# A change to a kernel

A Trainium2 kernel in raw Bass. Each change is traced through the code before it is run; then its result is given, and at the end why.

## The inputs

From the reference program:

~~~python
D_MODEL = 1024
BATCH = 1
SEQ = 256
DEPTH = 1
RET_HEADS = 4
RET_QK_DIM = 128
RET_V_DIM = 256
RET_CHUNK = 128
RET_QK_W = RET_HEADS * RET_QK_DIM
RET_V_W = RET_HEADS * RET_V_DIM
NA_HEADS = 8
NA_HEAD_DIM = 64
NA_W = NA_HEADS * NA_HEAD_DIM
GRID_W = 64
NA_WIN_ROWS = 8
NA_WIN_COLS = 16
NA_Q_BLOCK_COLS = 16
NA_K_BLOCK_COLS = 32
NA_REL_ROWS = 2 * NA_WIN_ROWS - 1
NA_REL_COLS = 2 * NA_WIN_COLS - 1
D_FF = 2816
RMS_EPS = 1e-6
ROPE_BASE = 10000.0
NEG_INF = -1e30
MIX_SPLITS = (RET_QK_W, RET_QK_W, RET_V_W, RET_V_W, NA_W, NA_W, NA_W, D_MODEL, D_MODEL)
MIX_IN_W = sum(MIX_SPLITS)
DEPTH_2 = 2
N_MIXERS = 2
N_A = (DEPTH_2 + 1) // 2
N_B = DEPTH_2 // 2
WIDTH = 3 * D_MODEL // 2
LRU_HEADS = 12
LRU_BLOCK = WIDTH // LRU_HEADS
CONV_A = 4
CONV_B = 3
LRU_C = 8.0
NORM_EPS = 1e-6
_drawn_inputs = setup_inputs
def setup_inputs(seed=0):
    out = dict(first_inputs(seed))
    for name, value in second_inputs(seed + 1).items():
        if name != "x":
            out[name + "_2"] = value
    return out
def setup_inputs(seed=0):
    import zlib
    import numpy as np
    out = dict(_drawn_inputs(seed))
    spreads = {}
    factors = {'na_rel_bias': 8.0,
     'ffn2_post_norm': 3.031,
     'norm_g_2': 3.491,
     'a_conv_b_2': 3.123,
     'a_gate_b_2': 8.0,
     'final_g_2': 2.836}
    for name, (base, spread) in spreads.items():
        noise = np.random.default_rng([zlib.crc32(name.encode()), seed]).standard_normal(out[name].shape)
        drawn = base * np.exp(spread * noise) if base else spread * noise
        out[name] = __import__('jax').numpy.asarray(drawn.astype(out[name].dtype))
    for name, factor in factors.items():
        out[name] = (out[name] * factor).astype(out[name].dtype)
    return out
~~~

## The kernel

This version passes the check below. Parts that the changes do not touch are left out, as marked.

~~~python
from contextlib import ExitStack
import numpy as np
import concourse.bass as bass
from concourse import mybir
F32 = mybir.dt.float32
F32R = mybir.dt.float32r
ALU = mybir.AluOpType
ACT = mybir.ActivationFunctionType
P = 128
S = 256
T = S // P
DM = 1024
KD = DM // P
FF = 2816
W2 = 1536
CH = W2 // P
RH, RQ, RV = 4, 128, 256
# ... lines 18 to 29 left out
UNIT = 512
GROUP = 4 * UNIT
RING = 6
STAGES = [("f1_in", 22), ("f1_out", 11), ("mix_in", 26), ("na_out", 2), ("ret_out", 4), ("mix_out", 4),
          ("f2_in", 22), ("f2_out", 11), ("a_in", 12), ("a_out", 6), ("b_in", 24), ("b_out", 6)]
NG = sum(n for _, n in STAGES)
FIRST_GROUP = {name: sum(n for _, n in STAGES[:i]) for i, (name, _) in enumerate(STAGES)}
GROUPS = dict(STAGES)
ACC_READERS = {"f1_in": "V" * 11, "f1_out": "V", "mix_in": "AVVVVVVVVAAAA", "na_out": "V", "mix_out": "V",
               "f2_in": "V" * 11, "f2_out": "V", "a_in": "AA", "a_out": "V", "b_in": "V" * 2, "b_out": "V"}
ACC_ORDER = "".join(ACC_READERS.values())
# ... lines 41 to 51 stand in the diff
TILES_BEFORE = {"f1_in": 0, "f2_in": TILES}
TURNS = (TILES + 1) // 2
QUADS = P // 32
MOVES = QUADS * QUADS
A_STRAIGHT, A_PAIRS = 4, 8
B_STRAIGHT, B_PAIRS = 4, 20
RELEASE = []
for _name, _n in STAGES:
    for _g in range(_n):
        if _name == "a_in" and _g >= A_STRAIGHT:
            RELEASE.append(("pair", _g - A_STRAIGHT + 1))
        elif _name == "b_in" and _g >= B_STRAIGHT:
# ... lines 64 to 75 left out
NEXT_GROUP = [FIRST_GROUP[name] for name in ("f1_in", "mix_in", "f2_in", "a_in", "b_in")] + [NG]
# ... lines 77 to 83 left out
def build(nc, first_in, weights, x_turned_in, x_in, gain0_in, gains, rot_in, colmask_in, dist_in, decay_in, lam_in, bias_in, gate_w_in,
          gate_b_in, conv_a_in, conv_ab_in, conv_b_in, out):
    with ExitStack() as ctx:
        base = nc.sbuf_base + (-nc.sbuf_base) % 32
        cursor = [base]
        def at(name, shape, dt, offset):
            return nc.alloc_sbuf_tensor_at(name, shape, dt, offset=offset)
# ... lines 91 to 96 left out
        def sem(name):
            return ctx.enter_context(nc.semaphore(name))
# ... lines 99 to 101 left out
        xT = sb("xT", [P, KD, 2, S], F32R)
# ... lines 103 to 108 left out
        gain0 = sb("gain0", [P, KD])
# ... lines 110 to 115 left out
        logit = sb("logit", [P, 2 * RH + CH])
        ls = [sb(f"ls{i}", [P, 2 * RH + CH]) for i in range(5)]
# ... lines 118 to 129 left out
        ret_sumsq = sb("ret_sumsq", [P, T, RH])
        ret_std = sb("ret_std", [P, T, RH])
        ret_rstd = sb("ret_rstd", [P, T, RH])
# ... lines 133 to 135 left out
        area = cursor[0] + (base - cursor[0]) % 1024
# ... lines 137 to 141 left out
        x_turned = at("x_turned", [P, KD // 2, 2, S], F32, temp_at)
# ... lines 143 to 146 left out
        turned = at("turned", [P, 2, 4, T, QUADS, 32], F32, area + 51200)
        hT_raw = at("hT_raw", [P, FF // P, T, QUADS, 32], F32, area + 22528)
        warm = at("warm", [P, P + 256], F32, area + 63488)
        nqT = at("nqT", [P, UNITS, P], F32, area)
        nkT = at("nkT", [P, NH // 2, S], F32, area + 8192)
# ... lines 152 to 159 stand in the diff
        ynaT_hi = at("ynaT_hi", [P, NH // 2, S], F32R, area + 12288)
        ynaT_lo = at("ynaT_lo", [P, NH // 2, S], F32R, temp_at + 4096)
        decay = at("decay", [P, RH, T, S], F32, area + 32768)
        decay_lo = at("decay_lo", [P, RH, T, S], F32R, area + 32768)
# ... lines 164 to 167 left out
        y_ret = at("y_ret", [P, T, RH * RV], F32, area + 40960)
        nv_b = [at(f"nv_b{b}", [P, NH * ND], F32, place)
                for b, place in enumerate((area + 49152, area + 51200, area + 64512, temp_at + 2048))]
        stage = at("stage", [P, T, 512], F32, area + 53248)
# ... lines 172 to 195 left out
        acc = ctx.enter_context(nc.psum_tensor("acc", [P, T, 2, UNIT], F32))
        aux = ctx.enter_context(nc.psum_tensor("aux", [P, 4, UNIT], F32))
# ... lines 198 to 212 left out
        bank_full = sem("bank_full")
        bank_hi = sem("bank_hi")
        bank_free = sem("bank_free")
        consts_in = sem("consts_in")
        x_landed = [sem(f"x_landed{t}") for t in range(T)]
        turned_landed = [sem(f"turned_landed{j}") for j in range(KD // 2)]
# ... lines 219 to 245 left out
        rot_done = sem("rot_done")
# ... lines 247 to 252 left out
        nv_spread = sem("nv_spread")
        nqk_copied = sem("nqk_copied")
        o_full = sem("o_full")
        y_hi = sem("y_hi")
        y_taken = sem("y_taken")
# ... lines 258 to 263 stand in the diff
        conv_head = sem("conv_head")
        g_full = sem("g_full")
        g_taken = sem("g_taken")
        iu_ready = sem("iu_ready")
        et_ready = sem("et_ready")
# ... lines 269 to 303 left out
        def _(sp):
# ... lines 305 to 320 left out
            for j in range(2, KD // 2):
                load_turned(j)
            for g in range(1, 3):
                for half, done in enumerate((part_landed[g - 1], landed[g])):
                    part = slice(half * GROUP // 2, (half + 1) * GROUP // 2)
                    sp.dma_start(raw[:, g, part], weights[g - 1][:, part]).then_inc(done, 16)
# ... lines 327 to 337 left out
            for h in range(2):
                sp.wait_ge(xn_ready, 2 * 2 * 5 + h + 1)
                part = slice(h * DM // 2, (h + 1) * DM // 2)
# ... lines 341 to 345 left out
        def _(pool):
# ... lines 347 to 360 left out
            for dst, src in ((colmask, colmask_in), (conv_a, conv_a_in), (conv_ab, conv_ab_in),
                             (conv_b, conv_b_in), (gate_b, gate_b_in), (rot, rot_in)):
                pool.dma_start(dst[:], src).then_inc(consts_in, 16)
            pool.dma_start(logit[:, 0:2 * RH], decay_in.partition_broadcast(P)).then_inc(consts_in, 16)
            pool.dma_start(logit[:, 2 * RH:], lam_in).then_inc(consts_in, 16)
# ... lines 366 to 371 left out
            def move_tiles(before):
                for p in range(TURNS):
                    chunks = 4 * p, min(4 * p + 4, FF // P)
                    n = chunks[1] - chunks[0]
                    pool.wait_ge(tile_turned, before + chunks[1] // 2)
                    for i in range(QUADS):
                        for q in range(QUADS):
                            quad = slice(32 * q, 32 * q + 32)
                            pool.dma_start(hT_raw[quad, chunks[0]:chunks[1], :, i, :].rearrange("p c t b -> p (c t) b"),
# ... lines 381 to 384 left out
            move_tiles(0)
            pool.wait_ge(bank_full, FIRST_FILL["t1"] + 4)
            pool.dma_start(dist[:], dist_in).then_inc(dist_in_s, 16)
            g.memset(nqT[64:128, :, 0:64], 0.0).then_inc(pad_set, 1)
# ... lines 389 to 394 stand in the diff
                    pool.wait_ge(consts_in, 16 * 8)
                if s >= 2:
                    pool.wait_ge(s_reduced, s - 1)
                g.tensor_tensor(bias_m[:, s % 2], bias_raw[:, s % 2],
# ... lines 399 to 402 left out
            mask_bias(1)
            for n in range(2 * T):
                t = n % T
                pool.wait_ge(acc_free_dve[t], ACC_ORDER[:FIRST_ACC["mix_in"] + (2, 5)[n // T]].count("V"))
# ... lines 407 to 416 stand in the diff
            pool.wait_ge(x_ready, 2 * 2 + 1)
            pool.dma_start(gate_w[:], gate_w_in).then_inc(gate_w_in_s, 16)
            pool.wait_ge(xn_ready, 16)
            load_gains(4, None, 7)
            def input_gates(chunks):
                for ch in chunks:
# ... lines 423 to 429 left out
        def _(act):
# ... lines 431 to 433 left out
            def round_group(g):
                act.wait_ge(landed[g % RING], 16 * (g // RING + 1))
                a.activation(w_hi[:, g % RING], raw[:, g % RING], ACT.Copy).then_inc(hi_done, 1)
# ... lines 437 to 440 left out
            def take_hi(stage_name, n, dst, bank, source=None, scale=1.0):
                act.wait_ge(bank_full, FIRST_FILL[stage_name] + n + 1)
                a.activation(dst, source if source is not None else aux[:, bank], ACT.Copy, scale=scale)\
                    .then_inc(bank_hi, 1)
            def norm(n, post, factor, stage_name):
# ... lines 446 to 462 left out
                def parts(t):
                    if n == 5:
                        return
                    for h in range(2):
                        take_hi(f"t{n}", 2 * t + h, xT_hi[:, 4 * h:4 * h + 4, t * P:(t + 1) * P], 2 * t + h,
                                source=aux[:, 2 * t + h].rearrange("p (c q) -> p c q", c=4))
# ... lines 469 to 483 left out
            def opening():
# ... lines 485 to 496 left out
                def round_unit(j):
                    act.wait_ge(unit_landed[j], 16)
                    part = slice(j * UNIT, (j + 1) * UNIT)
                    a.activation(w_hi[:, 0, part], raw[:, 0, part], ACT.Copy).then_inc(unit_hi, 1)
                def round_half(g, half):
                    part = slice(half * GROUP // 2, (half + 1) * GROUP // 2)
                    act.wait_ge(part_landed[g - 1] if g and half == 0 else landed[g], 16)
                    a.activation(w_hi[:, g, part], raw[:, g, part], ACT.Copy)\
# ... lines 505 to 524 left out
            def swiglu(which, normed):
# ... lines 526 to 539 left out
                def hidden_hi(j):
                    p = j // 2
                    act.wait_ge(tiles_moved[p % 2], 16 * MOVES * (before // TILES * TURNS // 2 + p // 2 + 1))
                    a.activation(hT_hi[:, 2 * j:2 * j + 2, :], hT_raw[:, 2 * j:2 * j + 2].rearrange("p c t i b -> p c (t i b)"),
                                 ACT.Copy).then_inc(tile_hi, 1)
# ... lines 545 to 585 left out
            def pair_hi(p):
# ... lines 587 to 589 left out
                for e in range(2):
                    i = a.activation(ynaT_hi[64 * e:64 * e + 64, p, :], aux[64 * e:64 * e + 64, 3, e * S:(e + 1) * S],
                                     ACT.Copy)
                i.then_inc(y_hi, 1)
            def ret_squares(h):
                act.wait_ge(bank_full, FIRST_FILL["rp"] + h + 1)
                for t in range(T):
                    i = a.activation(rot_b[:, t, 0:RV], aux[:, 0, t * RV:(t + 1) * RV], ACT.Square,
# ... lines 598 to 603 left out
            for c in range(13):
                for t in range(T):
# ... lines 606 to 608 left out
                    source = acc[:, t, par]
                    act.wait_ge(acc_full[t], c0 + c + 1)
                    if c == 0:
                        act_frees(t, a.activation(nv[:, t], source, ACT.Copy))
                    elif c in (2, 3):
                        for half in range(2):
                            a.activation(nqk_part[:, t, half], acc[:, t, half, S:2 * S], ACT.Copy,
                                         scale=ND ** -0.5 if c == 3 else 1.0).then_inc(nqk_copied, 1)
                    elif c in (5, 6):
                        a.activation(rv_hi[:, t, (c - 5) * 512:(c - 4) * 512], source, ACT.Copy).then_inc(rv_hi_done, 1)
                    elif c in (7, 8):
                        i = a.activation(y_ret[:, t, (c - 7) * 512:(c - 6) * 512], source, ACT.Tanh, scale=0.5)
                        i.then_inc(gate_ready[t], 1)
                    elif c >= 9:
                        dst, col = (m_ret, c - 9) if c < 11 else (m_na, c - 11)
                        act_frees(t, a.activation(dst[:, t, col * 512:(col + 1) * 512], source, ACT.Tanh, scale=0.5))
                    if 3 <= slot < 3 + RH:
# ... lines 626 to 633 left out
                    if 13 <= slot < 13 + RH:
                        h = slot - 13
                        act.wait_ge(bank_free, FIRST_FILL["rs"] + h + 1)
                        a.activation(decay_hi[h][:], decay[:, h], ACT.Copy).then_inc(decay_hi_done, 1)
                    if 18 <= slot < 22:
                        ret_squares(slot - 18)
# ... lines 640 to 651 stand in the diff
                    take_hi("merged", 2 * t + h, xT_hi[:, 4 * h:4 * h + 4, t * P:(t + 1) * P], 2 * t + h,
                            source=aux[:, 2 * t + h].rearrange("p (c q) -> p c q", c=4), scale=0.5)
                if t == 0:
                    round_to(FIRST_GROUP["mix_out"] + 4)
# ... lines 656 to 659 left out
            g0, c0, f0 = FIRST_GROUP["a_in"], FIRST_ACC["a_in"], FIRST_FILL["a_in"]
            def conv_start(f):
                if f < A_STRAIGHT:
                    act.wait_ge(bank_full, f0 + f + 1)
                else:
                    act.wait_ge(pair_full, f - A_STRAIGHT + 1)
                source = aux[:, f % 2] if f < A_STRAIGHT else pair_bank(f - A_STRAIGHT)
                for k in range(2):
                    ch = 2 * f + k
                    a.activation(u[:, ch], source[:, k * S:(k + 1) * S], ACT.Identity,
                                 bias=conv_ab[:, ch:ch + 1], scale=conv_a[:, ch, 3:4]).then_inc(conv_head, 1)
            def gates_of(ch):
                act.wait_ge(g_full, ch + 1)
                for k in range(2):
                    i = a.activation(ri[:, ch, k], aux[:, 2 + ch % 2, k * S:(k + 1) * S],
# ... lines 675 to 682 left out
            def gated_hi(n):
                act.wait_ge(yg_ready, n + 1)
                a.activation(yT_hi[:, 2 * n:2 * n + 2, :], yg[n].rearrange("p (c q) -> p c q", c=2), ACT.Copy)\
# ... lines 686 to 690 left out
            def stage_columns(c, t):
                act.wait_ge(acc_full[t], c0 + c + 1)
                act_frees(t, a.activation(a_stage[c][:, t], acc[:, t, c], ACT.Copy))
# ... lines 694 to 750 left out
            round_to(FIRST_GROUP["b_in"] + 1)
            load_sqrt()
            norm(*NORMS[4])
            g0, c0, f0 = FIRST_GROUP["b_in"], FIRST_ACC["b_in"], FIRST_FILL["b_in"]
            prods0 = ACC_ORDER[:c0].count("V")
            def b_gates(j, par, t):
# ... lines 757 to 759 left out
                a.activation(b_gate[:, t, P:2 * P], acc[:, t, par, 3 * P:4 * P], ACT.Copy).then_inc(gate_ready[t], 1)
            def b_hi(j, par):
                act.wait_ge(b_y_ready, 1 + j)
                dst = yT_hi[:, j, :] if isinstance(j, int) else yT_hi[:, bass.ds(j, 1), :].rearrange("p a q -> p (a q)")
                a.activation(dst, b_y[:, par], ACT.Copy).then_inc(bank_hi, 1)
            def b_second_parts(n):
                for half in range(2):
                    act.wait_ge(b_half_full, 2 * n + half + 1)
                    a.activation(b_parts[:, n % 2, half], acc[:, n % 2, half, S:2 * S], ACT.Copy)\
# ... lines 769 to 813 left out
        def _(dve):
# ... lines 815 to 817 left out
            def low_group(g, slot):
                dve.wait_ge(hi_done, g + 1)
                v.tensor_tensor(w_lo[:, slot], raw[:, slot], w_hi[:, slot].bitcast(F32), ALU.subtract)\
# ... lines 821 to 825 left out
            def low_half(g, half):
                assert split[0] == g
                slot, part = g % RING, slice(half * GROUP // 2, (half + 1) * GROUP // 2)
# ... lines 829 to 832 left out
                i = v.tensor_tensor(w_lo[:, slot, part], raw[:, slot, part], w_hi[:, slot, part].bitcast(F32),
                                    ALU.subtract)
# ... lines 835 to 839 left out
            def take_lo(stage_name, q, dst, hi, source, scale=None):
                dve.wait_ge(bank_hi, FIRST_SPLIT[stage_name] + q + 1)
                if scale is None:
                    i = v.tensor_tensor(dst, source, hi.bitcast(F32), ALU.subtract)
                else:
                    i = v.scalar_tensor_tensor(dst, source, scale, hi.bitcast(F32), ALU.mult, ALU.subtract)
                i.then_inc(bank_free, 1)
            def norm(n, post, factor, stage_name):
                posts = {1: 0, 2: 1, 3: 2}
                after = NEXT_GROUP[n]
                for t in range(T):
# ... lines 851 to 872 left out
                    for h in range(2):
                        part = slice(h * 512, (h + 1) * 512)
                        v.scalar_tensor_tensor(tmp[:, t, part], x[:, t, part], rstd[:, 2 + t:3 + t],
                                               gain_pre[:, part], ALU.mult, ALU.mult).then_inc(xn_ready, 1)
                    if n < 5:
                        for h in range(2):
                            cols = slice(t * P, (t + 1) * P)
                            take_lo(f"t{n}", 2 * t + h, xT_lo[:, 4 * h:4 * h + 4, cols],
                                    xT_hi[:, 4 * h:4 * h + 4, cols],
                                    aux[:, 2 * t + h].rearrange("p (c q) -> p c q", c=4))
                    if t == 0:
                        low_to(after + 3)
            def opening():
                def x_lo(j):
                    for e in range(2):
# ... lines 888 to 892 left out
                        i = v.scalar_tensor_tensor(xT_lo[:, k, :], x_turned[:, j, e], gain0[:, k:k + 1],
                                                   xT_hi[:, k, :].bitcast(F32), ALU.mult, ALU.subtract)
                    i.then_inc(xn_ready, 1)
                def low_unit(j):
                    dve.wait_ge(unit_hi, j + 1)
                    part = slice(j * UNIT, (j + 1) * UNIT)
                    v.tensor_tensor(w_lo[:, 0, part], raw[:, 0, part], w_hi[:, 0, part].bitcast(F32), ALU.subtract)\
# ... lines 900 to 926 left out
            def log_rates():
# ... lines 928 to 938 left out
                step(v.tensor_scalar(lrate[:], log_gamma[:, 2 * RH:], 8.0, None, ALU.mult))
                step(v.tensor_scalar(lrate_half[:], log_gamma[:, 2 * RH:], 4.0, None, ALU.mult))
                step(v.tensor_scalar(gate_b[:, :, 1], gate_b[:, :, 1], 0.5, None, ALU.mult))
            def swiglu(which):
# ... lines 943 to 951 left out
                def turn_tile(j):
# ... lines 953 to 955 left out
                    if p >= 2 and j % 2 == 0:
                        dve.wait_ge(tiles_moved[p % 2], 16 * MOVES * (before // TILES * TURNS // 2 + p // 2))
                    v.transpose(turned[:, p % 2, j % 2 * 2:j % 2 * 2 + 2].rearrange("p c t q b -> p (c t q b)"),
                                prod[:, j % 2].rearrange("p c t n -> p (c t n)")).then_inc(tile_turned, 1)
                def hidden_lo(j):
                    chunks = slice(2 * j, 2 * j + 2)
                    dve.wait_ge(tile_hi, before + j + 1)
                    v.tensor_tensor(hT_lo[:, chunks, :], hT_raw[:, chunks].rearrange("p c t i b -> p c (t i b)"),
                                    hT_hi[:, chunks, :].bitcast(F32), ALU.subtract).then_inc(tile_lo, 1)
# ... lines 965 to 1005 left out
            def copy_fill(name, n, copies):
                dve.wait_ge(bank_full, FIRST_FILL[name] + n + 1)
                for k, (dst, src) in enumerate(copies):
                    i = v.tensor_copy(dst, src)
                i.then_inc(bank_free, 1)
            def heads_of(bank):
                return aux[:, bank].rearrange("p (c q) -> p c q", c=4)
            def rotate(t, par, n):
                source = acc[:, t, par].rearrange("p (h s i) -> p h s i", h=RH, s=2)
                turned = rot_b[:, t].rearrange("p (h s i) -> p h s i", h=RH, s=2)
                v.tensor_tensor(stage[:, t].rearrange("p (a i) -> p a i", a=2 * RH),
                                acc[:, t, par].rearrange("p (a i) -> p a i", a=2 * RH),
                                rot[:, t, 0:1].to_broadcast([P, 2 * RH, 64]), ALU.mult)
                v.tensor_tensor(turned[:, :, 0], source[:, :, 1], rot[:, t, 2:3].to_broadcast([P, RH, 64]), ALU.mult)
                i = v.tensor_tensor(turned[:, :, 1], source[:, :, 0], rot[:, t, 1:2].to_broadcast([P, RH, 64]),
                                    ALU.mult)
                i.then_inc(acc_free_dve[t], 1)
            for c in range(13):
                for t in range(T):
                    par, slot = c % 2, 2 * c + t
                    if 2 <= slot < 2 + RH:
                        dve.wait_ge(dist_in_s, 16)
                        for h in (slot - 2,):
                            step(v.tensor_scalar(decay[:, h], dist[:, 0], log_gamma[:, h:h + 1], None, ALU.mult))
                            v.scalar_tensor_tensor(decay[:, h].rearrange("p a q -> p (a q)"),
                                                   dist[:, 1].rearrange("p a q -> p (a q)"),
                                                   log_gamma[:, RH + h:RH + h + 1],
# ... lines 1033 to 1038 left out
                        v.tensor_scalar(prob[:, n % 2], prob[:, n % 2], prob_rec[:, n:n + 1], None, ALU.mult)\
                            .then_inc(p_scaled, 1)
                    if slot == 2:
                        dve.wait_ge(acc_full[t], c0 + c + 1)
                        rotate(t, par, 0)
# ... lines 1044 to 1051 stand in the diff
                            dve.wait_ge(pad_set, 2)
                        for half in range(2):
                            p = 2 * t + half
                            dve.wait_ge(nqk_copied, p + 1)
                            queries = nqT[:, NB * p:NB * (p + 1)].rearrange("p b (e r c) -> p e r b c", e=2, r=GR)
                            for e in range(2):
                                rows = slice(64 * e, 64 * e + 64)
# ... lines 1059 to 1070 left out
                    if c in (5, 6):
                        part = slice((c - 5) * 512, (c - 4) * 512)
                        dve.wait_ge(rv_hi_done, 2 * (c - 5) + t + 1)
                        v.tensor_tensor(rv_lo[:, t, part], acc[:, t, par], rv_hi[:, t, part].bitcast(F32), ALU.subtract)\
                            .then_inc(acc_free_dve[t], 1)
                    if c in (7, 8):
                        dve.wait_ge(gate_ready[t], GATES_MIX + c - 6)
                        part = y_ret[:, t, (c - 7) * 512:(c - 6) * 512]
                        v.scalar_tensor_tensor(part, part, 1.0, acc[:, t, par], ALU.add, ALU.mult)\
                            .then_inc(acc_free_dve[t], 1)
# ... lines 1081 to 1089 stand in the diff
                        if s - 1 >= 2:
                            dve.wait_ge(o_full, s - 2)
                        v.tensor_copy(probT[:, (s - 1) % 2], aux[:, 2, 0:P]).then_inc(pT_copied, 1)
                    if 0 <= s < UNITS:
# ... lines 1094 to 1097 left out
                        v.tensor_tensor_reduce(out=neg_s[:, s % 2], in0=aux[:, 1, 0:P],
# ... lines 1099 to 1101 left out
                    if 12 <= slot < 16:
                        h = slot - 12
                        dve.wait_ge(bank_full, FIRST_FILL["rs"] + h + 1)
                        if h == 0:
                            dve.wait_ge(decay_done, RH)
                        flat = decay[:, h].rearrange("p a q -> p (a q)")
                        v.scalar_tensor_tensor(flat, aux[:, 0], RQ ** -0.5, flat, ALU.mult, ALU.mult)\
                            .then_inc(bank_free, 1)
                    if 14 <= slot < 14 + RH:
                        h = slot - 14
                        dve.wait_ge(decay_hi_done, h + 1)
                        v.tensor_tensor(decay_lo[:, h], decay[:, h], decay_hi[h][:].bitcast(F32), ALU.subtract)\
                            .then_inc(decay_lo_done, 1)
                    if 0 <= s - 2 < UNITS and (s - 2) % NB == NB - 1:
                        p = (s - 2) // NB
                        dve.wait_ge(y_hi, p + 1)
                        for e in range(2):
                            rows, cols = slice(64 * e, 64 * e + 64), slice(e * S, (e + 1) * S)
                            i = v.tensor_tensor(ynaT_lo[rows, p, :], aux[rows, 3, cols],
                                                ynaT_hi[rows, p, :].bitcast(F32), ALU.subtract)
                        i.then_inc(y_taken, 1)
                    if 18 <= slot < 22:
                        h = slot - 18
                        dve.wait_ge(ret_sq, h + 1)
                        for tt in range(T):
                            part = y_ret[:, tt, h * RV:(h + 1) * RV]
                            i = v.tensor_tensor(part, part, aux[:, 0, tt * RV:(tt + 1) * RV], ALU.mult)
                        i.then_inc(bank_free, 1)
                        if h == RH - 1:
                            dve.wait_ge(bank_free, FIRST_FILL["rp"] + RH)
                    if slot == 22:
                        dve.wait_ge(ret_std_s, 1)
                        step(v.reciprocal(ret_rstd[:], ret_std[:]))
                        for tt in range(T):
                            for h in range(RH):
# ... lines 1137 to 1150 stand in the diff
                v.scalar_tensor_tensor(m_na[:, t], m_na[:, t], 1.0, acc[:, t].rearrange("p h n -> p (h n)"),
                                       ALU.add, ALU.mult).then_inc(acc_free_dve[t], 1)
            for t in range(T):
                dve.wait_ge(acc_free_dve[t], ACC_ORDER[:FIRST_ACC["na_out"] + 1].count("V"))
# ... lines 1155 to 1157 left out
                for h in range(2):
                    part = slice(h * 512, (h + 1) * 512)
                    step(v.scalar_tensor_tensor(m_ret[:, t, part], m_ret[:, t, part], 1.0, aux[:, 2 * t + h],
# ... lines 1161 to 1167 left out
                for h in range(2):
                    cols, chunks = slice(t * P, (t + 1) * P), slice(4 * h, 4 * h + 4)
                    take_lo("merged", 2 * t + h, xT_lo[:, chunks, cols], xT_hi[:, chunks, cols], heads_of(2 * t + h),
# ... lines 1171 to 1174 left out
            g0, c0, f0 = FIRST_GROUP["a_in"], FIRST_ACC["a_in"], FIRST_FILL["a_in"]
            def conv_rest(f):
                dve.wait_ge(conv_head, 2 * f + 2)
                source = aux[:, f % 2] if f < A_STRAIGHT else pair_bank(f - A_STRAIGHT)
                for lag in (1, 2, 3):
                    for k in range(2):
                        ch = 2 * f + k
                        i = v.scalar_tensor_tensor(u[:, ch, lag:], source[:, k * S:(k + 1) * S - lag],
# ... lines 1183 to 1185 left out
                i.then_inc(bank_free if f < A_STRAIGHT else pair_taken, 1)
            def with_rate(m):
                four = slice(4 * m, 4 * m + 4)
# ... lines 1189 to 1192 left out
            def scans(m):
                four = slice(4 * m, 4 * m + 4)
# ... lines 1195 to 1209 left out
            def gated_lo(n):
                dve.wait_ge(bank_hi, FIRST_SPLIT["gate"] + n + 1)
                v.tensor_tensor(yT_lo[:, 2 * n:2 * n + 2].rearrange("p c q -> p (c q)"), yg[n],
                                yT_hi[:, 2 * n:2 * n + 2].rearrange("p c q -> p (c q)").bitcast(F32), ALU.subtract)\
# ... lines 1214 to 1260 left out
            low_to(FIRST_GROUP["b_in"] + 1)
            norm(*NORMS[4])
            g0, c0, f0, q0 = FIRST_GROUP["b_in"], FIRST_ACC["b_in"], FIRST_FILL["b_in"], FIRST_SPLIT["b_in"]
            gate0 = GATES_F2 + TILES
            def b_products(j, par, t):
                dve.wait_ge(gate_ready[t], j * 2 + (gate0 + 2))
                if not (isinstance(j, int) and j < 2):
                    dve.wait_ge(bank_full, f0 - 1 + j)
# ... lines 1269 to 1274 left out
            def b_short_conv(j, par):
                dve.wait_ge(bank_full, f0 + 1 + j)
                if not (isinstance(j, int) and j == 0):
                    dve.wait_ge(b_y_ready, j)
                p = aux[:, par, S:2 * S]
# ... lines 1280 to 1282 left out
                v.tensor_tensor(b_y[:, par], aux[:, par, 0:S], b_conv[:], ALU.mult).then_inc(b_y_ready, 1)
            def b_lo(j, par):
                dve.wait_ge(bank_hi, q0 + 1 + j)
                one = (slice(j, j + 1) if isinstance(j, int) else bass.ds(j, 1))
                v.tensor_tensor(yT_lo[:, one, :].rearrange("p a q -> p (a q)"), b_y[:, par],
                                yT_hi[:, one, :].rearrange("p a q -> p (a q)").bitcast(F32), ALU.subtract)\
                    .then_inc(bank_free, 1)
# ... lines 1290 to 1338 left out
            def final_norm():
# ... lines 1340 to 1346 left out
                for h in range(2):
                    part = slice(h * DM // 2, (h + 1) * DM // 2)
                    v.scalar_tensor_tensor(tmp[:, 0, part], x[:, 0, part], rstd[:, 2:3], gain_pre[:, part],
                                           ALU.mult, ALU.mult).then_inc(xn_ready, 1)
                for h in range(2):
                    part = slice(h * DM // 2, (h + 1) * DM // 2)
# ... lines 1353 to 1372 left out
        def _(pe):
            m = nc.tensor
            def product(dst, hi, lo, k, t, slot, unit, first, last):
                cols = slice(t * P, (t + 1) * P)
                w = slice(unit * UNIT, (unit + 1) * UNIT)
                m.matmul(dst, hi[:, k, cols], w_hi[:, slot, w], start=first, stop=False)
                m.matmul(dst, hi[:, k, cols], w_lo[:, slot, w], start=False, stop=False)
                return m.matmul(dst, lo[:, k, cols], w_hi[:, slot, w], start=False, stop=last)
# ... lines 1381 to 1383 left out
            def opening():
                def products(xT, w, g, t, units):
                    column, half = divmod(g, 2)
                    for unit in units:
                        k = 4 * half + unit
                        i = m.matmul(acc[:, t, column], xT[:, k, t * P:(t + 1) * P], w[:, g, unit * UNIT:(unit + 1) * UNIT],
                                     start=k == 0 and xT is xT_hi and w is w_hi,
                                     stop=k == KD - 1 and w is w_lo)
# ... lines 1392 to 1447 left out
            def wait_operand(fills):
                pe.wait_ge(bank_free, fills)
            def out_tile(st, n, t, hi, lo, chunks, target, done, between=None):
# ... lines 1451 to 1453 left out
                for kk in range(2):
# ... lines 1455 to 1457 left out
                    for half in range(2):
                        i = product(target(t, half), hi, lo, k, t, g % RING, 2 * kk + half, k == 0, k == chunks - 1)
                if n == chunks // 2 - 1:
                    i.then_inc(*done(t))
# ... lines 1462 to 1465 left out
            def last_by_halves(st, block, hi, lo, chunks):
                for half in range(2):
                    for n in block:
                        slot = (FIRST_GROUP[st] + n) % RING
                        for kk in range(2):
                            k = 2 * n + kk
                            i = product(acc[:, 1, half], hi, lo, k, 1, slot, 2 * kk + half, k == 0, k == chunks - 1)
                    i.then_inc(acc_full[1] if half else half_full, 1)
            def norm_transposes(n):
                def run(t):
                    for h in range(2):
                        pe.wait_ge(xn_ready, 4 * n + 2 * t + h + 1)
                        if FIRST_FILL[f"t{n}"]:
                            pe.wait_ge(bank_free, FIRST_FILL[f"t{n}"])
                        for c in range(4):
                            i = m.transpose(aux[:, 2 * t + h, c * P:(c + 1) * P],
                                            tmp[:, t, (4 * h + c) * P:(4 * h + c + 1) * P], ident[:])
                        i.then_inc(bank_full, 1)
                return run
            def out_stage(st, hi, lo, chunks, wait_chunk=lambda n: None, after_first=lambda: None, norm=None,
                          last=3, free=lambda t: None):
                groups = chunks // 2
                blocks = [(0, 1)] + [(n,) for n in range(2, groups - last)] + [tuple(range(groups - last, groups))]
                for block in blocks:
                    for t in range(T):
# ... lines 1491 to 1493 left out
                        if st == "b_out" and t == 1 and block[-1] == groups - 1:
                            last_by_halves(st, block, hi, lo, chunks)
                            continue
                        for n in block:
# ... lines 1498 to 1500 left out
                            out_tile(st, n, t, hi, lo, chunks, acc_target, lambda t: (acc_full[t], 1),
# ... lines 1502 to 1504 left out
            def first_columns(n, st, in_last=None):
                run = norm_transposes(n)
                g0 = FIRST_GROUP[st]
                def operand(t):
                    return lambda half: wait_operand(FIRST_FILL[f"t{n}"] + 2 * t + half + 1)
# ... lines 1510 to 1531 left out
            def transposes(bank, source, n_free):
                pe.wait_ge(bank_free, n_free)
                for c in range(4):
                    i = m.transpose(aux[:, bank, c * P:(c + 1) * P], source[:, c * P:(c + 1) * P], ident[:])
                i.then_inc(bank_full, 1)
            def pair_group(c, t):
                g = g0 + 2 * c + t
                pe.wait_ge(lo_done, g + 1)
                for half in range(2):
                    dst = acc[:, t, half]
                    for k in range(KD):
                        w = slice(2 * P * k + P * half, 2 * P * k + P * (half + 1))
                        m.matmul(dst, w_hi[:, g % RING, w], xT[:, k].rearrange("p a q -> p (a q)"),
                                 start=k == 0, stop=False)
                        i = m.matmul(dst[:, 0:S], w_lo[:, g % RING, w], xT[:, k, 0], start=False, stop=k == KD - 1)
                i.then_inc(acc_full[t], 1)
            def scores(s):
# ... lines 1549 to 1556 left out
                m.matmul(aux[:, 1, 0:P].rearrange("p (r c) -> p r c", r=GR), nqT[:, s], keys,
                         start=True, stop=True).then_inc(s_full, 1)
            def prob_transposes(s):
# ... lines 1560 to 1562 left out
                m.transpose(aux[:, 2, 0:P], prob[:, s % 2], ident[:]).then_inc(pT_full, 1)
            def attend(s):
                p, b = s // NB, s % NB
                pe.wait_ge(pT_copied, s + 1)
                if s == 0:
                    pe.wait_ge(nv_spread, 16 * NB * GR)
                elif b == 0:
                    pe.wait_ge(y_taken, p)
                tokens = aux[:, 3].rearrange("p (a c) -> p a c", c=GW)[:, :, b * QB:(b + 1) * QB]
# ... lines 1572 to 1585 stand in the diff
                    i.then_inc(bank_full, 1)
                if 18 <= slot < 22:
                    h = slot - 18
                    pe.wait_ge(bank_free, FIRST_FILL["rp"] + h)
                    if h == 0:
# ... lines 1591 to 1593 left out
                    cols = slice(h * RV, (h + 1) * RV)
                    for t in range(T):
                        dst, q = aux[:, 0, t * RV:(t + 1) * RV], slice(t * P, (t + 1) * P)
                        for k in range(T):
                            m.matmul(dst, decay_hi[h][:, k, q], rv_hi[:, k, cols], start=k == 0, stop=False)
                            m.matmul(dst, decay_lo[:, h, k, q], rv_hi[:, k, cols], start=False, stop=False)
                            i = m.matmul(dst, decay_hi[h][:, k, q], rv_lo[:, k, cols], start=False, stop=k == T - 1)
                    i.then_inc(bank_full, 1)
                s = slot - FIRST_UNIT
                if 0 <= s < 16:
                    scores(s)
                if 0 <= s - 1 < 16:
# ... lines 1606 to 1617 stand in the diff
                    wait_acc_free(pe, t, c0 + c)
                    pair_group(c, t)
                    extras(2 * c + t)
            for c in range(4, 13):
# ... lines 1622 to 1631 left out
            def aux_target(t, half):
                return aux[:, 2 * t + half]
            def merged_transposes(t):
                for h in range(2):
                    pe.wait_ge(merged_ready, 2 * t + h + 1)
                    bank = 2 * t + h
                    for c in range(4):
# ... lines 1639 to 1646 stand in the diff
                        merged_transposes(0)
            for t in range(T):
                wait_acc_free(pe, t, FIRST_ACC["mix_out"])
                for n in range(4):
                    pe.wait_ge(bank_free, FIRST_FILL["merged"] + 2 * t + n // 2 + 1)
                    out_tile("mix_out", n, t, xT_hi, xT_lo, KD, acc_target, lambda t: (acc_full[t], 1),
# ... lines 1653 to 1656 left out
            g0, c0, f0 = FIRST_GROUP["a_in"], FIRST_ACC["a_in"], FIRST_FILL["a_in"]
            n_act = ACC_ORDER[:c0].count("A")
            def staged_transposes(c):
                for t in range(T):
                    pe.wait_ge(acc_free_act[t], n_act + c + 1)
                for f in (2 * c, 2 * c + 1):
                    pe.wait_ge(bank_free, f0 + max(0, f - 1))
                    for j in range(2):
                        for t in range(T):
                            col = (2 * (f % 2) + j) * P
                            i = m.transpose(aux[:, f % 2, j * S + t * P:j * S + (t + 1) * P],
                                            a_stage[c][:, t, col:col + P], ident[:])
                    i.then_inc(bank_full, 1)
            def lru_gates(ch):
                if ch < 8:
                    pe.wait_ge(bank_free, f0 + ch // 2 + 1)
# ... lines 1673 to 1678 left out
                for k in range(2):
                    i = m.matmul(aux[:, 2 + ch % 2, k * S:(k + 1) * S], gate_w[:, ch, k], u[:, ch], start=True, stop=True)
                i.then_inc(g_full, 1)
            def pair_product(b, half):
# ... lines 1683 to 1689 left out
                dst, slot = pair_bank(b)[:, half * S:(half + 1) * S], g % RING
                for k in range(KD):
                    w = slice(2 * P * k + P * half, 2 * P * k + P * (half + 1))
                    m.matmul(dst, w_hi[:, slot, w], xT_hi[:, k, :], start=k == 0, stop=False)
                    m.matmul(dst, w_hi[:, slot, w], xT_lo[:, k, :], start=False, stop=False)
                    i = m.matmul(dst, w_lo[:, slot, w], xT_hi[:, k, :], start=False, stop=k == KD - 1)
# ... lines 1696 to 1710 left out
            g0, c0, f0 = FIRST_GROUP["b_in"], FIRST_ACC["b_in"], FIRST_FILL["b_in"]
            n_dve = ACC_ORDER[:c0].count("V")
            def b_transposes(j, par):
                for t in range(T):
                    pe.wait_ge(acc_free_dve[t], n_dve + 1 + j)
                if isinstance(j, int) and j < 2:
                    pe.wait_ge(bank_free, f0)
                else:
                    pe.wait_ge(b_y_ready, j - 1)
                for k in range(2):
                    for t in range(T):
                        i = m.transpose(aux[:, par, k * S + t * P:k * S + (t + 1) * P],
                                        b_prod[:, par, t, k * P:(k + 1) * P], ident[:])
                i.then_inc(bank_full, 1)
            def b_pair(n):
# ... lines 1726 to 1731 left out
                for half in range(2):
                    dst = acc[:, n % 2, half]
                    for k in range(KD):
                        w = slice(2 * P * k + P * half, 2 * P * k + P * (half + 1))
                        m.matmul(dst, w_hi[:, g % RING, w], xT[:, k].rearrange("p a q -> p (a q)"),
                                 start=k == 0, stop=False)
                        i = m.matmul(dst[:, 0:S], w_lo[:, g % RING, w], xT[:, k, 0], start=False, stop=k == KD - 1)
                    i.then_inc(b_half_full, 1)
            first_columns(4, "b_in")
# ... lines 1741 to 1745 left out
            out_stage("b_out", yT_hi, yT_lo, CH, lambda n: pe.wait_ge(bank_free, f0 + 2 * n + 2),
                      free=lambda t: pe.wait_ge(b_summed, B_PAIRS - 1 + t))
def _stream(inputs):
    def columns(w, order):
        w = w.reshape(KD, P, -1)[:, :, order]
        w = w.reshape(2, 4, P, order.shape[0], UNIT).transpose(3, 0, 2, 1, 4)
        return w.reshape(-1, P, GROUP)
    def pairs(w, order):
        w = w.reshape(KD, P, -1)[:, :, order]
# ... lines 1755 to 1761 left out
    mix_starts = {"rq": 0, "rk": 512, "rv": 1024, "rg": 2048, "nq": 3072, "nk": 3584, "nv": 4096,
                  "gr": 4608, "gn": 5632}
    mix = np.array([np.arange(mix_starts[n] + 512 * c, mix_starts[n] + 512 * (c + 1))
                    for n, c in (("nv", 0), ("rq", 0), ("rk", 0), ("rv", 0), ("rv", 1),
# ... lines 1766 to 1788 left out
def kernel(**inputs):
# ... lines 1790 to 1805 left out
    arrays = {
        "first_in": stream[0].reshape(P, 4, UNIT).transpose(1, 0, 2),
        "weights": stream[1:],
        "x_turned_in": a["x"][0].T.reshape(KD // 2, 2, P, S).transpose(0, 2, 1, 3).reshape(KD // 2, P, 2 * S),
        "x_in": a["x"][0],
        "gain0_in": a["ffn1_pre_norm"].reshape(KD, P).T,
# ... lines 1812 to 1834 left out
~~~

## The check

Each version is built for the chip and then run in the instruction-level simulator with its race detector on. The run must end, and the outputs must be finite and agree with the reference within bounds. A version can fail by a data race, a semaphore race, a deadlock, NaN or inf, wrong values, a read of memory that it has not written, or a refusal by the build. The simulator fills memory that was never written with NaN and refuses most reads of bytes that still belong to an earlier tile.

## Change 1, to the kernel above

~~~diff
--- before.py
+++ after.py
@@ -41,11 +41,11 @@
 FIRST_ACC = {}
 for _name in ACC_READERS:
     FIRST_ACC[_name] = sum(len(v) for k, v in ACC_READERS.items() if k in FIRST_ACC)
-FILL_COUNTS = [("t1", 4), ("rq", 2), ("rk", 2), ("rs", 4), ("rp", 4),
-               ("yret", 4), ("merged", 4), ("t2", 4), ("t3", 4),
+FILL_COUNTS = [("t1", 4), ("rk", 2), ("rs", 4), ("rp", 4),
+               ("merged", 4), ("t2", 4), ("t3", 4),
                ("a_in", 4), ("t4", 4), ("b_in", 12)]
 FIRST_FILL = {name: sum(n for _, n in FILL_COUNTS[:i]) for i, (name, _) in enumerate(FILL_COUNTS)}
-SPLIT_COUNTS = [("t1", 4), ("yret", 4), ("merged", 4), ("t2", 4), ("t3", 4), ("gate", 6), ("t4", 4), ("b_in", 12)]
+SPLIT_COUNTS = [("t1", 4), ("merged", 4), ("t2", 4), ("t3", 4), ("gate", 6), ("t4", 4), ("b_in", 12)]
 FIRST_SPLIT = {name: sum(n for _, n in SPLIT_COUNTS[:i]) for i, (name, _) in enumerate(SPLIT_COUNTS)}
 WARM = 4
 TILES = 11
@@ -152,8 +152,12 @@
         nv = at("nv", [P, T, NH * ND], F32, area + 12288)
         yretT_hi = at("yretT_hi", [P, KD, S], F32R, area)
         yretT_lo = at("yretT_lo", [P, KD, S], F32R, area + 24576)
+        yr_turned = at("yr_turned", [P, KD, T, QUADS, 32], F32, area + 53248)
+        yr_moved = at("yr_moved", [P, KD, T, QUADS, 32], F32, area + 24576)
         rqT = at("rqT", [P, RH, S], F32, area + 16384)
         rkT = at("rkT", [P, RH, S], F32, area + 20480)
+        rq_turned = at("rq_turned", [P, RH, T, QUADS, 32], F32, area + 20480)
+        rq_moved = rqT[:].rearrange("p h (t i b) -> p h t i b", t=T, b=32)
         m_ret = at("m_ret", [P, T, DM], F32, area + 16384)
         rv_hi = at("rv_hi", [P, T, RH * RV], F32R, area + 24576)
         rv_lo = at("rv_lo", [P, T, RH * RV], F32R, gains_at)
@@ -258,6 +262,9 @@
         ret_sq = sem("ret_sq")
         ret_std_s = sem("ret_std_s")
         y_ret_ready = sem("y_ret_ready")
+        rq_tiles_turned, rq_landed = sem("rq_tiles_turned"), sem("rq_landed")
+        yr_tiles_turned, yr_landed = sem("yr_tiles_turned"), sem("yr_landed")
+        yr_hi, yr_lo = sem("yr_hi"), sem("yr_lo")
         ret_acc_full = sem("ret_acc_full")
         merged_ready = sem("merged_ready")
         gate_w_in_s = sem("gate_w_in_s")
@@ -389,6 +396,12 @@
             pool.wait_ge(pad_set, 1)
             g.memset(nqT[0:64, :, 64:128], 0.0).then_inc(pad_set, 1)
             pool.wait_ge(pad_set, 2)
+            def move_blocks(dst, src, done):
+                for i in range(QUADS):
+                    for q in range(QUADS):
+                        pool.dma_start(dst[32 * q:32 * q + 32, :, :, i, :].rearrange("p c t b -> p (c t) b"),
+                                       src[32 * i:32 * i + 32, :, :, q, :].rearrange("p c t b -> p (c t) b"))\
+                            .then_inc(done, 16)
             def mask_bias(s):
                 pool.wait_ge(bias_in_s[s % 2], 16 * (s // 2 + 1))
                 if s == 0:
@@ -407,10 +420,15 @@
                 g.tensor_tensor(stage[:, t], stage[:, t], rot_b[:, t], ALU.add).then_inc(rot_done, 1)
                 if n:
                     mask_bias(n + 1)
+                if n == 1:
+                    pool.wait_ge(rq_tiles_turned, T)
+                    move_blocks(rq_moved, rq_turned, rq_landed)
             for s in range(2 * T + 1, UNITS):
                 mask_bias(s)
             pool.wait_ge(bank_full, FIRST_FILL["rp"] + RH)
             load_gains(2, 3, 4)
+            pool.wait_ge(yr_tiles_turned, T)
+            move_blocks(yr_moved, yr_turned, yr_landed)
             pool.wait_ge(xn_ready, 12)
             load_gains(3, 5, 6)
             move_tiles(TILES)
@@ -640,12 +658,10 @@
                     if slot == 22:
                         a.activation(ret_std[:], ret_sumsq[:], ACT.Sqrt, bias=eps4[:], scale=4.0 / RV)\
                             .then_inc(ret_std_s, 1)
-                    if slot in (24, 25):
-                        tt = slot - 24
-                        for h in range(2):
-                            bank = h
-                            take_hi("yret", 2 * tt + h, yretT_hi[:, 4 * h:4 * h + 4, tt * P:(tt + 1) * P], bank,
-                                    source=aux[:, bank].rearrange("p (c q) -> p c q", c=4))
+            act.wait_ge(yr_landed, 16 * MOVES)
+            for t in range(T):
+                a.activation(yretT_hi[:, :, t * P:(t + 1) * P], yr_moved[:, :, t].rearrange("p c i b -> p c (i b)"),
+                             ACT.Copy).then_inc(yr_hi, 1)
             round_to(FIRST_GROUP["mix_out"] + 1)
             for t in range(T):
                 for h in range(2):
@@ -1044,8 +1060,6 @@
                     low_to(g0 + 2 * c + 4 + t)
                     if slot in (3, 8, 9):
                         dve.wait_ge(acc_full[t], c0 + c + 1)
-                        if c == 4:
-                            dve.wait_ge(bank_full, FIRST_FILL["rq"] + t + 1)
                         rotate(t, par, T * (c // 4) + t)
                     if c == 2:
                         if t == 0:
@@ -1081,9 +1095,14 @@
                         if c == 8 and t == 1:
                             for tt in range(T):
                                 dve.wait_ge(acc_free_dve[tt], ACC_ORDER[:c0 + c + 1].count("V"))
-                    if slot in (6, 7, 10, 11):
-                        name, dst = ("rq", rqT) if slot < 10 else ("rk", rkT)
-                        copy_fill(name, t, [(dst[:, :, t * P:(t + 1) * P], heads_of(0))])
+                    if slot in (4, 5):
+                        dve.wait_ge(rot_done, t + 1)
+                        v.transpose(rq_turned[:, :, t].rearrange("p c q b -> p c (q b)"),
+                                    stage[:, t].rearrange("p (c n) -> p c n", c=RH)).then_inc(rq_tiles_turned, 1)
+                    if slot in (10, 11):
+                        if t == 0:
+                            dve.wait_ge(rq_landed, 16 * MOVES)
+                        copy_fill("rk", t, [(rkT[:, :, t * P:(t + 1) * P], heads_of(0))])
                     s = slot - FIRST_UNIT
                     if 0 <= s - 1 < UNITS:
                         dve.wait_ge(pT_full, s)
@@ -1137,14 +1156,16 @@
                                 part = y_ret[:, tt, h * RV:(h + 1) * RV]
                                 i = v.tensor_scalar(part, part, ret_rstd[:, tt, h:h + 1], None, ALU.mult)
                             i.then_inc(y_ret_ready, 1)
-                    if slot in (24, 25):
-                        tt = slot - 24
-                        cols = slice(tt * P, (tt + 1) * P)
-                        for h in range(2):
-                            chunks = slice(4 * h, 4 * h + 4)
-                            take_lo("yret", 2 * tt + h, yretT_lo[:, chunks, cols], yretT_hi[:, chunks, cols],
-                                    heads_of(h))
+                        for tt in range(T):
+                            dve.wait_ge(y_ret_ready, tt + 1)
+                            v.transpose(yr_turned[:, :, tt].rearrange("p c q b -> p c (q b)"),
+                                        y_ret[:, tt].rearrange("p (c n) -> p c n", c=KD)).then_inc(yr_tiles_turned, 1)
             low_to(FIRST_GROUP["ret_out"] + 4)
+            for t in range(T):
+                dve.wait_ge(yr_hi, t + 1)
+                cols = slice(t * P, (t + 1) * P)
+                v.tensor_tensor(yretT_lo[:, :, cols], yr_moved[:, :, t].rearrange("p c i b -> p c (i b)"),
+                                yretT_hi[:, :, cols].bitcast(F32), ALU.subtract).then_inc(yr_lo, 1)
             for t in range(T):
                 dve.wait_ge(acc_full[t], FIRST_ACC["na_out"] + 1)
                 dve.wait_ge(acc_free_act[t], ACC_ORDER[:FIRST_ACC["na_out"]].count("A"))
@@ -1572,14 +1593,15 @@
                 m.matmul(tokens, nv_b[b][:, p * P:(p + 1) * P], probT[:, s % 2].rearrange("p (a c) -> p a c", c=QB),
                          start=True, stop=True).then_inc(o_full, 1)
             def extras(slot):
-                if slot in (6, 7, 10, 11):
+                if slot in (10, 11):
                     t = slot % 2
-                    n = slot - 6 if slot < 10 else slot - 8
-                    pe.wait_ge(rot_done, n + 1)
-                    transposes(0, stage[:, t], FIRST_FILL["rq"] + n)
+                    pe.wait_ge(rot_done, T + t + 1)
+                    transposes(0, stage[:, t], FIRST_FILL["rk"] + t)
                 if 12 <= slot < 16:
                     h = slot - 12
                     pe.wait_ge(bank_free, FIRST_FILL["rs"] + h)
+                    if h == 0:
+                        pe.wait_ge(rq_landed, 16 * MOVES)
                     for k in range(T):
                         i = m.matmul(aux[:, 0, k * S:(k + 1) * S], rkT[:, h, k * P:(k + 1) * P], rqT[:, h, :],
                                      start=True, stop=True)
@@ -1606,12 +1628,6 @@
                     prob_transposes(s - 1)
                 if 0 <= s - 2 < 16:
                     attend(s - 2)
-                if slot in (24, 25):
-                    t = slot - 24
-                    pe.wait_ge(y_ret_ready, t + 1)
-                    for h in range(2):
-                        transposes(h, y_ret[:, t, h * 512:(h + 1) * 512],
-                                   FIRST_FILL["yret"] + 2 * t)
             first_columns(1, "mix_in")
             for c in (2, 3):
                 for t in range(T):
@@ -1639,8 +1655,8 @@
                         i = m.transpose(aux[:, bank, c * P:(c + 1) * P],
                                         m_ret[:, t, (4 * h + c) * P:(4 * h + c + 1) * P], ident[:])
                     i.then_inc(bank_full, 1)
-            pe.wait_ge(bank_free, FIRST_FILL["yret"] + 4)
             for t in range(T):
+                pe.wait_ge(yr_lo, t + 1)
                 for n in range(4):
                     out_tile("ret_out", n, t, yretT_hi, yretT_lo, KD, aux_target, lambda t: (ret_acc_full, 1))
                     if t == 1 and n == 1:
~~~

### Trace

1. The diff, hunk by hunk.
- `FILL_COUNTS` loses "rq" and "yret", `SPLIT_COUNTS` loses "yret". New starts: t1 0, rk 4, rs 6, rp 10, merged 14.
- New SBUF names: `yr_turned` (area+53248, 8192 B), `yr_moved` (area+24576, 8192 B), `rq_turned` (area+20480, 4096 B); `rq_moved` is a view of `rqT`.
- Six new semaphores.
- Pool: `move_blocks`, 16 DMAs, each +16 on `done`.
- Pool: rq move at n == 1; yr move after `load_gains(2, 3, 4)`.
- ACT: "yret" `take_hi` out; a copy `yr_moved` to `yretT_hi` after `yr_landed`.
- DVE: wait on `bank_full` "rq" removed at c == 4.
- DVE: `v.transpose` of `stage` into `rq_turned` at slots 4, 5; the rk `copy_fill` waits for `rq_landed`.
- DVE: "yret" `take_lo` out; transposes of `y_ret` into `yr_turned` at slot 22; `yretT_lo` from `yr_moved`.
- PE: rq transposes out; "rs" waits for `rq_landed`.
- PE: "yret" transposes out.
- PE: `ret_out` waits on `yr_lo`.

2. Counts. `MOVES` = 16, so a move gives 16 × 16 = 256 = `16 * MOVES`, the full count. PE rk transposes wait `rot_done` ≥ 3, 4 (Pool n = 2, 3) and `bank_free` ≥ 4, 5; `copy_fill` waits `bank_full` ≥ 5, 6; "rs" h = 0 waits `bank_free` ≥ 6. After "rp" both counters stand at 14 = `FIRST_FILL["merged"]`. Consistent.

3. Values. The Trainium skill, "VectorE: DVE Perf Modes", states that the DVE transpose turns 32×32 blocks only. So `rq_turned[32i+a, h, t, q, b]` = `stage[32i+b, t, 128h+32q+a]`. The DMA puts it at `dst[32q+a, h, t, i, b]`: partition = feature, column = token t·128+32i+b. That equals the old PE result. The `(c t)` merge has t step 128 and c step 256; each DMA moves 128 B runs, the form of `move_tiles`, fp32 to fp32.

4. `rq_turned` shares bytes 20480..24576 with `rkT`. Is `rkT` written while the DMAs read? `dve.wait_ge(rq_landed, 16 * MOVES)` at slot 10 precedes `copy_fill`. Closed. `rqT` is read by PE only after the same wait. `m_ret` (16384..24576) is written from c = 9, as before, after "rs".

5. Deadlock on the rq path. DVE slot 4 waits `rot_done` ≥ 1: Pool n = 0 needs `acc_free_dve[0]` ≥ 13 ("AV" in mix_in), raised by `rotate` at slot 2. Slot 5 waits `rot_done` ≥ 2, from `rotate` at slot 3. Pool at n == 1 runs `mask_bias(2)`, which holds `pool.wait_ge(s_reduced, s - 1)` = 1, before the move. `s_reduced` comes from slot `FIRST_UNIT`, whose value is left out. If it lay after slot 10, Pool n = 2 would already have blocked `rot_done` ≥ 3 needed by PE at slot 10 in the passing code. If it equals 10: DVE slot 10 waits `rq_landed` before the reduce, but in the passing code PE at slot 10 waits `rot_done` ≥ 3 before `scores(0)`, a cycle already. So it is below 10, and no cycle shows.

6. The removed wait at c == 4. `stage[:, t]` holds the rotated queries. Old reader: PE, ordered by `bank_full` before `rotate` rewrote it. New reader: `v.transpose(..., stage[:, t]...)` at slot 4 + t. Next writer: `v.tensor_tensor(stage[:, t]...)` in `rotate` at slot 8 + t, same engine. Is this write-after-read ordered? At slot 8 DVE waits on `acc_full[0]` ≥ c0+5. PE reaches column 4 after `wait_acc_free` for column 2 or 3, raised by DVE instructions of slots 4 to 7. For t = 0: at slot 4 the c == 2 block is issued before the transpose, so its increment does not cover it; slot 6 (c = 3) is issued after, but the lines of `wait_acc_free` are left out. The Trainium skill, "PSUM — Partial Sum Buffer", states that the VectorE queue is strict FIFO; the read precedes the write by several instructions, and `step(...)` waits at slots 4 and 5 (slot 5 after the t = 0 transpose) lie in between. Further, `low_to(g0 + 2 * c + 4 + t)` at slots 6, 7 raises `lo_done` after both transposes, and PE waits on `lo_done` for later groups before raising `acc_full`. Column 4 uses groups g0+8, g0+9; `low_to` at slot 4 asks for groups below g0+8, slot 5 below g0+9, before the slot-5 transpose, so g0+9 is left to slot 6. The chain for t = 1 is not fully shown by the printed lines: it runs through `lo_done`, and PE's wait on it for column 4 is left out. A risk, not a finding.

7. `yr_turned` covers 53248..61440; `stage` is 53248..57344. `stage` is last read by PE at slot 11, before "rs" and "rp", which DVE has waited on by slot 22 (`dve.wait_ge(bank_free, FIRST_FILL["rp"] + RH)`). What lives at 57344..61440 is left out. `nv_b[2]` sits at 64512; `nv_b[1]` ends at 51200+2048 = 53248. `m_na`, `prob`, `neg_s`, `bias_m`, `decay_hi` have unseen places. `turned` (51200 + 2·4·2·4·32·4 = 8192, to 59392) is idle in this stage.

8. `yr_moved` at 24576..32768 overlays `rv_hi`, whose last reader is PE "rp" h = 3. Pool passes `pool.wait_ge(bank_full, FIRST_FILL["rp"] + RH)` = 14 before the move. DVE's reads of `rv_hi` (c = 5, 6) precede `yr_tiles_turned`. Closed.

9. `yretT_lo` has the same bytes as `yr_moved`. `yretT_lo[:, c, t·128+n]` is at c·1024 + t·512 + 4n; `yr_moved[:, c, t, i, b]` at c·1024 + t·512 + 128i + 4b: element for element in place. ACT's read for t ends before `yr_hi` ≥ t+1; the t = 0 write does not touch the t = 1 columns ACT still reads. The first read under the name `yr_moved` follows the DMA writes under that name; PE reads `yretT_lo` after `yr_lo`.

10. `yretT_hi` at area..8192 overlays `nqT`, last read by `scores(15)`. The old write came after PE's slot-24 `bank_full`. The new write follows `yr_landed` and ACT's whole loop, including `pair_hi(3)`, which needs `attend(15)` and so follows `scores(15)`. Ordered through ACT's own waits, provided `pair_hi(3)` sits in the loop; its call is left out.

11. Removed `pe.wait_ge(bank_free, FIRST_FILL["yret"] + 4)`. `ret_out` writes aux banks 0..3. Last readers: bank 0 DVE "rp" (slot 21), bank 1 the reduce, bank 2 the `probT` copy, bank 3 the `ynaT_lo` subtract after `y_hi`. All are DVE instructions of the loop, issued before the one that raises `yr_lo`, as they were before the old `take_lo`. ACT's bank 3 reads are covered by `dve.wait_ge(y_hi, p + 1)`, bank 0 by `ret_sq`. `merged_transposes` follow `merged_ready`. Closed.

12. Deadlock on the yr path. Pool finishes `mask_bias` up to 15 (needs `s_reduced` ≥ 14, inside the DVE loop), then moves. ACT waits `yr_landed` before `round_to(mix_out + 1)`; DVE runs `low_to(ret_out + 4)` before `yr_hi`. `ret_out` + 4 equals the `mix_out` start; `low_to` needs rounds up to there. If ACT's in-loop rounds stopped short, DVE would wait `hi_done` while ACT waits only on Pool, and ACT raises `yr_hi` then rounds: no cycle. PE needs none of these before `yr_lo`, except `na_out` groups, which ACT rounds without waiting on PE's `ret_out`.

13. Weighing. Counts, layout and aliasing of `rkT`, `rv_hi`, `yretT_lo` close. The open points are the same-engine reuse of `stage` (step 6) and the unseen tenant of 57344..61440 (step 7). The riskiest new access is the DMA write into `yr_moved` over `rv_hi`, closed by `pool.wait_ge(bank_full, FIRST_FILL["rp"] + RH)`. The forecast is a pass, with a data race as the likeliest alternative.

Verdict before the run: it passes the check (chance of passing: 60 in 100).

### Result

The version passed the check. It also gave the right result on a Trainium2 chip.

## Why change 1 passed

A near version read memory that it had not written, or went out of bounds:

~~~text
RuntimeError: Attempt to read data for sbuf tensor rqT_104 (id: 61) accessed memory that's potentially conflicting with
  - rq_moved_107 (line 90, 
~~~

From that version to this one:

~~~diff
--- before.py
+++ after.py
@@ -158,5 +158,5 @@
         rkT = at("rkT", [P, RH, S], F32, area + 20480)
         rq_turned = at("rq_turned", [P, RH, T, QUADS, 32], F32, area + 20480)
-        rq_moved = at("rq_moved", [P, RH, T, QUADS, 32], F32, area + 16384)
+        rq_moved = rqT[:].rearrange("p h (t i b) -> p h t i b", t=T, b=32)
         m_ret = at("m_ret", [P, T, DM], F32, area + 16384)
         rv_hi = at("rv_hi", [P, T, RH * RV], F32R, area + 24576)
~~~

The easiest place to break was the name under which the moved queries land. Pool writes them with `move_blocks(rq_moved, rq_turned, rq_landed)`, and PE reads them as `rqT[:, h, :]` in the "rs" matmuls. The change removed the `copy_fill` into `rqT`, so these DMAs are its only printed writer.

The line that keeps this right is `rq_moved = rqT[:].rearrange("p h (t i b) -> p h t i b", t=T, b=32)`. It is a view of `rqT`, so writer and reader use one tensor, and `pe.wait_ge(rq_landed, 16 * MOVES)` (256) orders them.

The near version allocated `rq_moved` with `at(...)` at area + 16384: the same 4096 bytes per partition under a second name. The message reports a read of `rqT_104` conflicting with `rq_moved_107`; the reader is likely the first "rs" matmul. The rule comes from the message: the simulator refuses most reads of bytes last written under another tensor's name, whatever wait orders it. Addresses and waits are the same in both versions, so the near version likely computes the same values on a chip (not run).

`yr_moved` needs no view. It is read under its own name, and DVE writes `yretT_lo` under that name before PE reads it after `yr_lo`.

The trace in hindsight. No step decided it fully. Step 1 noted "`rq_moved` is a view of `rqT`", but step 4 closed `rqT` on the wait alone, which the near version also had. The name check appears only in step 9, for `yr_moved`.

Step 5 holds in "So it is below 10": 10 and above are excluded through `rot_done` ≥ 3, which Pool raises at n = 2 after `mask_bias(2)`. Step 6 is false in this point: the `step(...)` of slot 4 is issued before the slot-4 transpose, so it does not lie between that read of `stage` and the next write; of the two, only the one of slot 5 does, and only for t = 0.

Steps 5, 6, 7 and 10 rested on left-out lines (`FIRST_UNIT`, `wait_acc_free`, bytes 57344..61440, the `pair_hi` call). The pass settles for the race detector the reuse of `stage` and the place of `yr_turned`.

To carry over. When a DMA move replaces a copy as the writer of a buffer, check that the destination is a view of the tensor the reader names, or that the reader's tensor is written under its own name before the first read; most reads of bytes last written under the name of a second allocation at the same offset are refused by the simulator even with the right wait.
